# A change to a kernel

A Trainium2 kernel in Tile. Each change is traced through the code before it is run; then its result is given, and at the end why.

## The inputs

From the reference program:

~~~python
D_MODEL = 1024
BATCH = 1
SEQ = 1024
DEPTH = 2
DEC_BATCH = 8
DEC_SEQ = 8
PAST_LEN = 512
PAGE_SIZE = 128
N_META = 16
N_A_LAYERS = DEPTH // 2
N_B_LAYERS = DEPTH - N_A_LAYERS
H_A = 8
DK_A = D_MODEL // (2 * H_A)
DV_A = D_MODEL // H_A
CHUNK_A = 64
GATE_CAP = 15.0
H_B = 16
DH_B = D_MODEL // H_B
Q_BLOCK = 128
D_FF = -(-8 * D_MODEL // (3 * 256)) * 256
EPS = 1e-6
kernel_name = 'fox_mlstm_yoco_step'
_drawn_inputs = setup_inputs
def setup_inputs(seed: int = 0) -> dict:
    key = jax.random.key(seed)
    ks = jax.random.split(key, 32)
    f32 = jnp.float32
    n_pages = PAST_LEN // PAGE_SIZE
    n_phys = (DEC_BATCH * n_pages * 5) // 4
    HK, HV, HD = H_A * DK_A, H_A * DV_A, H_B * DH_B
    def nrm(k, shape, scale=1.0):
        return jax.random.normal(k, shape, f32) * scale
    def gain(k, shape):
        return 1.0 + 0.05 * jax.random.normal(k, shape, f32)
    page_table = jax.random.permutation(ks[8], n_phys)[:DEC_BATCH * n_pages].reshape(DEC_BATCH, n_pages).astype(jnp.int32)
    return {
        'x_prompt': nrm(ks[0], (BATCH, SEQ, D_MODEL)),
        'x_sample': nrm(ks[1], (DEC_BATCH, DEC_SEQ, D_MODEL)),
        'state_C': nrm(ks[2], (N_A_LAYERS, DEC_BATCH, H_A, DK_A, DV_A), 0.5),
        'state_n': nrm(ks[3], (N_A_LAYERS, DEC_BATCH, H_A, DK_A), 0.5),
        'state_m': nrm(ks[4], (N_A_LAYERS, DEC_BATCH, H_A)),
        'cache_k': nrm(ks[5], (n_phys, PAGE_SIZE, H_B, DH_B)),
        'cache_v': nrm(ks[6], (n_phys, PAGE_SIZE, H_B, DH_B)),
        'cache_logf': jax.nn.log_sigmoid(3.0 + nrm(ks[7], (n_phys, PAGE_SIZE, H_B))),
        'page_table': page_table,
        'meta_tokens': nrm(ks[9], (N_META, D_MODEL)),
        'norm_a': gain(ks[10], (N_A_LAYERS, D_MODEL)),
        'w_in_a': nrm(ks[11], (N_A_LAYERS, D_MODEL, 2 * HK + 2 * HV + 2 * H_A), D_MODEL ** -0.5),
        'b_ig_a': nrm(ks[12], (N_A_LAYERS, H_A), 0.5),
        'b_fg_a': 3.0 + nrm(ks[13], (N_A_LAYERS, H_A), 0.5),
        'mh_norm_a': gain(ks[14], (N_A_LAYERS, H_A, DV_A)),
        'w_out_a': nrm(ks[15], (N_A_LAYERS, HV, D_MODEL), HV ** -0.5),
        'norm_kv': gain(ks[16], (D_MODEL,)),
        'w_kvf': nrm(ks[17], (D_MODEL, 2 * HD + H_B), D_MODEL ** -0.5),
        'b_fg_b': 3.0 + nrm(ks[18], (H_B,), 0.5),
        'k_norm_b': gain(ks[19], (DH_B,)),
        'norm_b': gain(ks[20], (N_B_LAYERS, D_MODEL)),
        'w_qo_b': nrm(ks[21], (N_B_LAYERS, D_MODEL, HD + D_MODEL), D_MODEL ** -0.5),
        'q_norm_b': gain(ks[22], (N_B_LAYERS, DH_B)),
        'w_out_b': nrm(ks[23], (N_B_LAYERS, HD, D_MODEL), HD ** -0.5),
        'norm_ffn': gain(ks[24], (DEPTH, D_MODEL)),
        'w_gate_up': nrm(ks[25], (DEPTH, D_MODEL, 2 * D_FF), D_MODEL ** -0.5),
        'w_down': nrm(ks[26], (DEPTH, D_FF, D_MODEL), D_FF ** -0.5),
        'norm_final': gain(ks[27], (D_MODEL,)),
    }
def setup_inputs(seed=0):
    import zlib
    import numpy as np
    out = dict(_drawn_inputs(seed))
    spreads = {}
    factors = {'cache_logf': 2.945, 'norm_b': 8.0, 'q_norm_b': 8.0}
    for name, (base, spread) in spreads.items():
        noise = np.random.default_rng([zlib.crc32(name.encode()), seed]).standard_normal(out[name].shape)
        drawn = base * np.exp(spread * noise) if base else spread * noise
        out[name] = __import__('jax').numpy.asarray(drawn.astype(out[name].dtype))
    for name, factor in factors.items():
        out[name] = (out[name] * factor).astype(out[name].dtype)
    return out
~~~

## The kernel

This version passes the check below. Parts that the changes do not touch are left out, as marked.

~~~python
from contextlib import ExitStack
import concourse.bass as bass
import concourse.tile as tile
from concourse import mybir
from concourse.masks import make_identity
F32 = mybir.dt.float32
F32R = mybir.dt.float32r
I32 = mybir.dt.int32
AF = mybir.ActivationFunctionType
ALU = mybir.AluOpType
AX = mybir.AxisListType
PSUM = bass.MemoryType.PSUM
DRAM = bass.MemoryType.DRAM
P = 128
D = 1024
KT = D // P
NB, NQ = 8, 8
NS = NB * NQ
NM = 16
SEQ = 1024
T0 = NS + NM
T = T0 + SEQ
NP = NM + SEQ
TT = [(0, T0)] + [(T0 + P * i, T0 + P * (i + 1)) for i in range(SEQ // P)]
NT = len(TT)
GRP = [(0, 1, 2), (3, 4, 5), (6, 7, 8)]
TS = [(TT[g[0]][0], TT[g[-1]][1]) for g in GRP]
SL = max(b - a for a, b in TS)
HA, DK, DV = 8, 64, 128
HB, DH = 16, 64
DFF = 2816
NF = DFF // P
PAGE, NPG = 128, 4
PAST = PAGE * NPG
EPS = 1e-6
CAP = 15.0
# ... lines 37 to 42 stand in the diff
        self.n = 0
    def pool(self, name, bufs=1, **kw):
        if kw.get("space") is not DRAM:
            kw.setdefault("reuse_waits", "tile")
        return self.tc.tile_pool(name=name, bufs=bufs, **kw)
    def uid(self, s):
        self.n += 1
        return f"{s}_{self.n}"
    def mm3(self, ps, sh, sl, mh, ml, first, last):
        mm = self.nc.tensor.matmul
        mm(ps, sh, mh, start=first, stop=False)
        mm(ps, sh, ml, start=False, stop=False)
        mm(ps, sl, mh, start=False, stop=last)
    def consts(self):
        nc, I = self.nc, self.I
        c = self.ctx.enter_context(self.pool("const"))
        self.dram = self.ctx.enter_context(self.tc.tile_pool(name="scr", bufs=1, space=DRAM))
# ... lines 60 to 62 left out
        self.ones = c.tile([P, P], F32, name="ones")
        nc.vector.memset(self.ones, 1.0)
        self.eps = c.tile([P, 1], F32, name="eps")
        nc.vector.memset(self.eps, EPS)
        self.gain = c.tile([P, NG], F32, name="gain")
# ... lines 68 to 84 left out
    def load_w(self, pieces, g=None, nk=KT, keep=None):
        nc = self.nc
        n = sum(p.shape[1] for p in pieces)
        new = lambda pool, nm, dt, bufs: pool.tile([P, max(nk * n, self.wmin)], dt, name=self.uid(nm), tag=nm, bufs=bufs)[
            :, : nk * n].rearrange("p (k n) -> p k n", k=nk)
        if self.slots:
            x = self.slot
            cut = lambda t: t[:, : nk * n].rearrange("p (k n) -> p k n", k=nk)
            raw = cut(self.slots[x % 2])
            self.slot += 1
        else:
            raw = new(self.wp, "wraw", F32, self.wbufs[0])
        if self.slots and not keep:
            hi, lo = (cut(self.slots[y]) for y in (2 + x % 4, 6 + x % 4))
        else:
            pool, bufs = (keep, 1) if keep else (self.wp, self.wbufs[1])
            hi, lo = (new(pool, nm, F32R, bufs) for nm in ("whi", "wlo"))
        o = 0
        for p in pieces:
            w = p.shape[1]
            nc.sync.dma_start(raw[:, :, o : o + w], p.rearrange("(k p) n -> p k n", p=P))
            o += w
        if g is None:
            self.split(raw, hi, lo)
        else:
            for k in range(nk):
                gk = self.gain[:, g + k : g + k + 1]
                nc.scalar.activation(hi[:, k], raw[:, k], AF.Copy, scale=gk)
                nc.vector.scalar_tensor_tensor(out=lo[:, k], in0=raw[:, k], scalar=gk, in1=hi[:, k].bitcast(F32),
                                               op0=ALU.mult, op1=ALU.subtract)
        return hi, lo
    def split(self, src, hi, lo):
        self.nc.scalar.copy(hi, src)
        self.nc.vector.tensor_tensor(out=lo, in0=src, in1=hi.bitcast(F32), op=ALU.subtract)
# ... lines 119 to 134 left out
    def new_x(self, t):
        n = TS[t][1] - TS[t][0]
        self.X[t] = tuple(
            self.xp.tile([P, KT, n], F32R, name=self.uid(f"x{t}{s}"), tag=f"x{t}{s}") for s in "hl"
        )
        return self.X[t]
    def x_tile(self, i, k):
# ... lines 142 to 144 left out
        xh, xl = self.X[t]
        return xh[:, k, a:b], xl[:, k, a:b]
    def fm_cols(self, ps, wh, wl, t):
        xh, xl = self.X[t]
        for k in range(KT):
            self.mm3(ps, wh[:, k, :], wl[:, k, :], xh[:, k, :], xl[:, k, :], k == 0, k == KT - 1)
    def tm_proj(self, pieces, g, pp, tag, bufs, evac, then=None):
# ... lines 152 to 156 left out
        for i, (t0, t1) in enumerate(TT):
            m = t1 - t0
            ps = pp.tile([P, 512], F32, name=self.uid("tmps"), tag=tag, bufs=bufs)
            for k in range(KT):
                wh, wl = halves[k // 4]
                xh, xl = self.x_tile(i, k)
                self.mm3(ps[:m, :n], xh, xl, wh[:, k % 4, :], wl[:, k % 4, :], k == 0, k == KT - 1)
# ... lines 164 to 166 left out
    def add_sq(self, H, t, m, sp, x):
        nc = self.nc
        t0, t1 = TS[t]
        n = t1 - t0
        if x == 0:
            self.sums[t] = sp.tile([P, SL], F32, name=self.uid("ns"), tag="ns", bufs=2)
            nc.scalar.activation(self.sums[t][:, :n], H[t][:, m], AF.Square)
            return
        sq = sp.tile([P, SL], F32, name=self.uid("nq"), tag="nq", bufs=2)[:, :n]
# ... lines 176 to 182 stand in the diff
        ps = pp.tile([P, 512], F32, name=self.uid("nps"), tag="n")
        nc.tensor.matmul(ps[:, :n], self.ones, self.sums[t][:, :n], start=True, stop=True)
        r = sp.tile([P, SL], F32, name=self.uid("nr"), tag="nr")[:, :n]
        nc.scalar.activation(r, ps[:, :n], AF.Sqrt, scale=1.0 / D, bias=self.eps)
        for i in GRP[t]:
            yield
            rs = r[:, TT[i][0] - t0 : TT[i][1] - t0]
            nc.vector.reciprocal(rs, rs)
# ... lines 191 to 197 stand in the diff
                for k in range(2):
                    nc.vector.scalar_tensor_tensor(
                        out=y[:, k], in0=H[t][:, 2 * z + k], scalar=self.gain[:, g + 2 * z + k : g + 2 * z + k + 1],
                        in1=r, op0=ALU.mult, op1=ALU.mult)
            nc.scalar.copy(xh[:, ks, :], y)
            yield
            nc.vector.tensor_tensor(out=xl[:, ks, :], in0=y, in1=xh[:, ks, :].bitcast(F32), op=ALU.subtract)
    def run(self):
        nc, tc, I, O, ctx = self.nc, self.tc, self.I, self.O, self.ctx
        self.consts()
        self.hD = self.dram.tile([P, KT, T], F32, name="hD")
        self.X = {}
        self.wmin = 0
        self.slots = None
        cy, cb = ExitStack(), ExitStack()
        with ExitStack() as c1:
            self.xp = c1.enter_context(self.pool("x"))
            with ExitStack() as c2:
                vp = c2.enter_context(self.pool("vH"))
                vt = [vp.tile([P, 3 * HA * (DV + 1)], F32, name=f"vA{t}") for t in range(3)]
                heads = self.phase_a(vt)
                H = [v[:, : KT * (t1 - t0)].rearrange("p (k n) -> p k n", k=KT) for v, (t0, t1) in zip(vt, TS)]
                self.mlp(H, I["w_out_a"][0], 0, heads, cb)
            ys = cy.enter_context(self.pool("yS")).tile([P, KT, T0], F32, name="yS")
            self.phase_b(ys, cy.enter_context(self.pool("wg7")), cb)
            self.attend_prompt(ys)
            cy.close()
            hp = c1.enter_context(self.pool("H"))
            H = [hp.tile([P, KT, t1 - t0], F32, name=f"Ht{t}") for t, (t0, t1) in enumerate(TS)]
            self.mlp(H, I["w_out_b"][0], 1)
# ... lines 228 to 235 stand in the diff
            wp = cw.enter_context(self.pool(self.uid("slots"), side="right"))
            self.slot = 0
# ... lines 238 to 243 stand in the diff
                load = lambda e, t: e.dma_start(H[t], self.hD[:, :, TS[t][0] : TS[t][1]])
                ws = []
                for m in range(KT):
                    cut = lambda a: a[:, : KT * P].rearrange("p (k n) -> p k n", k=KT)
                    if cb:
                        raw = wp.tile([P, KT, P], F32, name=self.uid("woraw"), tag="raw", bufs=1) if m < 4 else cut(slots[m % 2])
                    else:
                        raw = cut(slots[1 - m % 2])
                    nc.sync.dma_start(raw, w[:, m * P : (m + 1) * P].rearrange("(k p) n -> p k n", p=P))
                    if (m < 4) == bool(cb):
                        both = wp.tile([P, 2, KT, P], F32R, name=self.uid("wo2"), tag="both", bufs=4)
                        ws.append((both[:, 0], both[:, 1]))
                    else:
                        ws.append((cut(slots[2 + m % 4]), cut(slots[6 + m % 4])))
                    self.split(raw, *ws[m])
                    t = m // 3
                    if m in (1, 4, 7) and (t == 0 or not heads):
                        load(nc.gpsimd if heads else nc.sync, t)
                def unit(t, m, x):
                    n = TS[t][1] - TS[t][0]
                    ps = pp.tile([P, 512], F32, name=self.uid("pops"), tag="po")
# ... lines 265 to 271 stand in the diff
                    for x in range(3):
                        unit(0, x, x)
                        for _ in range(2):
                            gate(1)
                    while gate(1):
                        pass
                    load(nc.gpsimd, 1)
                    H2 = [2]
                    for t, m in ((0, 3), (1, 0), (1, 1), (0, 4), (1, 2), (0, 5), (1, 3), (0, 6), (1, 4), (0, 7), (1, 5),
                                 (1, 6), (1, 7)):
                        unit(t, m, m)
                        if not gate(2) and H2:
                            load(nc.gpsimd, H2.pop())
                    run = (x for t in range(2) for x in norm(t))
                else:
                    for m in range(KT):
                        unit(0, m, m)
                    run = norm(0)
                    for m in range(KT):
                        unit(1, m, m)
                        next(run, None)
# ... lines 293 to 318 stand in the diff
        return f
    return deco
@_add(Net)
def load_x(self):
    nc, I = self.nc, self.I
    with self.pool("lx", bufs=2) as lp, self.pool("lxp", bufs=2, space=PSUM) as pp:
        gr = lp.tile([P, D], F32, name="gr", bufs=1)
        nc.scalar.dma_start(gr, I["norm_a"][0].partition_broadcast(P))
        for i, (t0, t1) in enumerate(TT):
            n = t1 - t0
            if i % 3 == 0:
                self.new_x(i // 3)
            xin = lp.tile([P, D], F32, name="xin", bufs=3)
# ... lines 332 to 336 left out
            xn = lp.tile([P, D], F32, name="xn")
# ... lines 338 to 344 left out
            for g in range(2):
                ks = slice(4 * g, 4 * g + 4)
# ... lines 347 to 351 left out
                xh, xl = self.X[i // 3]
# ... lines 353 to 361 left out
    nc, I, O = self.nc, self.I, self.O
# ... lines 363 to 373 left out
        self.fin = (tm, den, ssq)
# ... lines 375 to 392 left out
        pp = c3.enter_context(self.pool("ppA", bufs=2, space=PSUM))
# ... lines 394 to 432 left out
        def heads(gp, pp, tag="gh", op=None):
# ... lines 434 to 454 left out
    nc, I = self.nc, self.I
# ... lines 456 to 468 left out
        on = sp.tile([P, PAST], F32, name="cso")
        ps = pp.tile([P, 512], F32, name="csps")
        for n in range(NPG):
            nc.tensor.transpose(ps[:, n * P : n * P + P], lp[:, n].rearrange("p b h -> p (b h)"), self.ident)
        nc.scalar.activation(lt, ps, AF.Copy, scale=-1.0)
# ... lines 474 to 480 left out
    nc, I, O = self.nc, self.I, self.O
    tm, den, ssq = self.fin
    if True:
        bias = kp.tile([P, 16], F32, name="gbias")
# ... lines 485 to 593 left out
    nc, I, O = self.nc, self.I, self.O
# ... lines 595 to 597 left out
        for _ in range(n):
            next(fill, None)
    C = [kp.tile([P, 4, DV + 1], F32, name=f"C{a}") for a in range(3)]
    E = mybir.EngineType
# ... lines 602 to 606 left out
        load = lambda i: self.chunk_load(i, sets[i % 3], *args)
# ... lines 608 to 663 left out
    ps = pp.tile([P, P], F32, name="nnp", tag="cps")
# ... lines 665 to 671 left out
def chunk_load(self, i, rp, pp, kp, C, v, qkD, eD, wD, tm, eb=None):
    nc = self.nc
    t0, t1 = TT[i]
# ... lines 675 to 685 left out
    return dict(qk=qk, eb=eb, qw=qw, kw=kw)
@_add(Net)
def first_load(self, R, sp):
    nc, I = self.nc, self.I
# ... lines 690 to 703 left out
    ps = pp.tile([P, 512], F32, name="n0p", tag="sps")
# ... lines 705 to 753 left out
        ps = pp.tile([P, 2, DV + 1], F32, name=f"cp{i}{z}", tag="cps")
# ... lines 755 to 766 left out
def chunk_out(self, i, R, rp, pp, kp, C, v, qkD, eD, wD, tm, den, ssq, f, sp=None, exp=None):
# ... lines 768 to 770 left out
    at, qw = R["eb"], R["qw"]
    W = 96
    nps = []
    def done(ps, g, hs):
        hx = slice(hs[0], hs[0] + 3, 2)
        nc.vector.tensor_copy(den[:L, i, hx], ps[:L, :, DV])
        if i == 0:
            y = R["y"][g]
            nc.scalar.copy(y[:L], ps[:L, :, :DV])
            nps.append((y, hx))
        else:
            nc.scalar.copy(v(i)[:L, hx, :DV], ps[:L, :, :DV])
    new = lambda g: pp.tile([P, 2, DV + 1], F32, name=f"nps{i}{g}", tag="nps")
# ... lines 784 to 856 left out
    ps = pp.tile([P, P], F32, name="nnp", tag="cps")
# ... lines 858 to 864 left out
def norm_heads(self, t, v, rp):
# ... lines 866 to 875 left out
    nc.scalar.activation(f, f, AF.Sqrt, scale=1.0 / DV, bias=self.eps)
    yield
    nc.vector.reciprocal(f, f)
    nc.vector.tensor_tensor(out=f, in0=f, in1=rd, op=ALU.mult)
    for x, i in enumerate(GRP[t]):
        L = TT[i][1] - TT[i][0]
        nc.vector.tensor_tensor(
            out=v(i)[:L, :, :DV], in0=v(i)[:L, :, :DV], in1=f[:L, x, :].unsqueeze(2).broadcast_to([L, HA, DV]),
            op=ALU.mult)
        yield
@_add(Net)
def gate_head(self, t, h, v, og, gp, pp, tag):
    nc = self.nc
    yh, yl = self.X[t] if h else self.new_x(t)
    g0, g1 = TS[t]
    n = g1 - g0
    ps = pp.tile([P, 512], F32, name=self.uid("ghps"), tag=tag)
    for i in GRP[t]:
        t0, t1 = TT[i]
        nc.tensor.transpose(ps[:, t0 - g0 : t1 - g0], v(i)[: t1 - t0, h, :DV], self.ident[: t1 - t0, : t1 - t0])
    y = gp.tile([P, SL], F32, name=self.uid("yg"), tag="yg", bufs=3)
    nc.vector.scalar_tensor_tensor(out=y[:, :n], in0=ps[:, :n], scalar=self.gain[:, G_MH + h : G_MH + h + 1],
# ... lines 898 to 974 stand in the diff
    self.nc.scalar.dma_start(g, self.I["norm_final"].partition_broadcast(P))
    return g
@_add(Net)
def final(self, H, t, gr, sp, pools):
    nc, O = self.nc, self.O
    pp, pn = pools
    s0 = TS[t][0]
    ss = pn.tile([P, 512], F32, name=self.uid("fss"), tag="n")
    r = sp.tile([P, 3], F32, name=self.uid("fr"), tag="fr", bufs=2)
    nc.vector.memset(r, 1.0)
    tiles = [(x, i, TT[i][0], TT[i][1]) for x, i in enumerate(GRP[t])]
    turned = []
# ... lines 987 to 994 stand in the diff
            if (x, g) == (0, 1):
                for y, _, a, b in tiles:
                    nc.tensor.matmul(ss[: b - a, y : y + 1], self.sums[t][:, a - s0 : b - s0], self.ones[:, 0:1],
                                     start=True, stop=True)
                    nc.scalar.activation(r[: b - a, y : y + 1], ss[: b - a, y : y + 1], AF.Sqrt, scale=1.0 / D,
                                         bias=self.eps[: b - a])
                nc.vector.reciprocal(r, r)
            if x == 0 and g == 0:
                continue
            for xx, gg in (((0, 0), (0, 1)) if x == 0 else ((x, g),)):
# ... lines 1005 to 1017 stand in the diff
    self.value_scratch()
# ... lines 1019 to 1028 stand in the diff
                self.mm3(ps[:m, :256], xh, xl, wh[:, k % 4, :], wl[:, k % 4, :], k == 0, k == KT - 1)
            nc.scalar.copy(vs[:m, x], ps[:m, :256])
            for _ in norm:
                pass
        self.value_rows(vs, 3 * t, slice(0, 256))
@_add(Net)
def value_scratch(self):
    scr = lambda n, s: self.dram.tile(s, F32, name=n)
    self.vD = scr("vD", [NP, D])
    self.vsD = scr("vsD", [NS, D])
@_add(Net)
def value_rows(self, t, i0, cs):
    O = self.O
    n = t.shape[1]
    flat = lambda a: a.rearrange("t h d -> t (h d)")
    for po, so in ((flat(O["p_v"][0]), flat(O["s_v"].rearrange("b t h d -> (b t) h d"))), (self.vD, self.vsD)):
# ... lines 1045 to 1051 left out
def phase_b(self, ys, w7, cb):
    nc, I, O = self.nc, self.I, self.O
# ... lines 1054 to 1062 left out
    with self.pool("fb", bufs=2) as fp, self.pool("fbp", bufs=2, space=PSUM) as pp:
# ... lines 1064 to 1076 left out
        flat = lambda a: a.rearrange("t h d -> t (h d)")
# ... lines 1078 to 1096 left out
                raw = fp.tile([P, NT, 256], F32, name=self.uid("raw"), tag="raw")
                nc.gpsimd.memset(raw[NS:, 0, :], 0.0)
                ss = fp.tile([P, NT, 4], F32, name=self.uid("ss"), tag="ss")
# ... lines 1100 to 1146 left out
        w0 = gate(0)
        n = TS[0][1]
        ps = pp.tile([P, 512], F32, name="og0ps", tag="b", bufs=4)
# ... lines 1150 to 1174 left out
        with self.tc.manual_schedule(engines={mybir.EngineType.PE}):
# ... lines 1176 to 1179 left out
    self.slots = None
@_add(Net)
def forget(self, lf):
    nc, I, O = self.nc, self.I, self.O
# ... lines 1184 to 1200 left out
        on = fp.tile([HB, NP], F32, name="onB")
# ... lines 1202 to 1205 left out
        ps = pp.tile([P, 8, HB], F32, name="fgcq", tag="fg")
# ... lines 1207 to 1210 left out
def softmax_rows(self, pool, s, n, mx, cq, tag, bufs=3, divide=True):
# ... lines 1212 to 1223 left out
    nc, I, O = self.nc, self.I, self.O
# ... lines 1225 to 1228 left out
    on = sp.tile([P, NQ], F32, name="cson")
# ... lines 1230 to 1290 left out
    nc, I, O = self.nc, self.I, self.O
# ... lines 1292 to 1301 left out
        for _ in range(n):
            next(fill, None)
    def load(b):
        if b:
            self.load_page(sk, b)
        nck = s2.tile([P, PAST], F32, name=f"nck{b}", tag="nck")
        (nc.sync if b else nc.scalar).dma_start(nck, self.csE[b])
        vp = []
        for n in range(NPG):
            p = s2.tile([P, D], F32, name=f"vp{b}{n}", tag="vp", bufs=6)
            nc.sync.dma_start(p, I["cache_v"][bass.DynSlice(self.pages[b * NPG + n], 1)].rearrange(
                "a p h d -> (a p) (h d)"))
            vp.append(p)
        Q = qb[b % 2]
        for z in range(2):
            r = slice(z * 64, z * 64 + 64)
            for u in range(2):
                c = (2 * u + z) * NQ
                nc.vector.tensor_copy(Q[r, u::2, c : c + NQ], qt[r, u::2, b * NQ : (b + 1) * NQ])
        rows[b] = dict(kp=self.page.pop(b), vp=vp, nck=nck, Q=Q)
# ... lines 1322 to 1332 left out
            R["ps"] = pp.tile([P, PAST], F32, name=f"sps{b}", tag="s", bufs=1)
        for u in range(2):
            for c in range(4):
                nc.tensor.matmul(R["ps"][32 * c : 32 * c + 32, n * PAGE : (n + 1) * PAGE], R["Q"][:, 2 * c + u, :],
                                 R["kT", n][:, 2 * c + u, :], start=(u == 0), stop=(u == 1))
# ... lines 1338 to 1340 left out
        pn = R["pn"] = pp.tile([P, 512], F32, name=f"spn{b}", tag="sn", bufs=1)
# ... lines 1342 to 1346 left out
        nc.vector.tensor_tensor_reduce(out=s[:, :PAST], in0=R["ps"], in1=R["nck"], scale=1.0, scalar=NEG, op0=ALU.add,
                                       op1=ALU.max, accum_out=mx[:, 0:1])
# ... lines 1349 to 1353 left out
        s, pn = R["s"], R["pn"]
        pt = R["pt"] = s2.tile([P, 5, P], F32, name=f"ptS{b}", tag="ptS", bufs=1)
        ps = pp.tile([P, 4, P], F32, name=f"ptp{b}", tag="kt")
# ... lines 1357 to 1361 left out
    def product(b):
        R = rows[b]
        pt = R["pt"]
        po = R["po"] = pp.tile([P, 512], F32, name=f"po{b}", tag="po", bufs=1)
        for n in range(NPG + 1):
            for c in range(4):
                src, m = (R["vp"][n], P) if n < NPG else (vn, NS)
                nc.tensor.matmul(po[32 * c : 32 * c + 32, :256], pt[:m, n, 32 * c : 32 * c + 32],
                                 src[:, 256 * c : 256 * c + 256], start=(n == 0), stop=(n == NPG))
        od = s2.tile([P, 4, DH], F32, name=f"od{b}", tag="od", bufs=1)
        nc.vector.scalar_tensor_tensor(out=od, in0=po[:, :256].rearrange("p (x d) -> p x d", x=4), scalar=R["r"],
                                       in1=dm, op0=ALU.mult, op1=ALU.mult)
        o1 = R["o1"] = s2.tile([P, DH], F32, name=f"o1{b}", tag="o1", bufs=1)
        nc.vector.tensor_reduce(out=o1, in_=od.rearrange("p x d -> p d x"), op=ALU.add, axis=AX.X)
# ... lines 1376 to 1429 left out
        nm = sp.tile([P, NM], F32, name=f"nm{g}")
# ... lines 1431 to 1442 left out
        pn = pp.tile([P, 512], F32, name=f"mps{g}", tag="sn", bufs=1)
# ... lines 1444 to 1462 left out
    for _ in fill:
# ... lines 1464 to 1500 left out
        def place_k(hp, nm=None):
# ... lines 1502 to 1528 left out
        first, firstc, firsts = {}, {}, {}
# ... lines 1530 to 1532 left out
        first[1], firstc[1] = place_k(1), place_c(1)
# ... lines 1534 to 1541 left out
        first[0] = [place_k(0, "qh")]
# ... lines 1543 to 1577 left out
                    ps = [pp.tile([P, 512], F32, name=f"sp{hp}_{qb}_{c}_{z}", tag="sp", bufs=3) for z in range(2)]
# ... lines 1579 to 1693 left out
        E = mybir.EngineType
        with tc.manual_schedule(engines={E.PE, E.DVE, E.Activation, E.Pool}):
# ... lines 1696 to 1759 left out
    arrays, I, O = {}, {}, {}
# ... lines 1761 to 1763 left out
        I[name] = nc.dram_tensor(f"in_{name}", a.shape, _mybir.dt.from_np(a.dtype), kind="ExternalInput").ap()
# ... lines 1765 to 1770 left out
~~~

## The check

Each version is built for the chip and then run in the instruction-level simulator with its race detector on. The run must end, and the outputs must be finite and agree with the reference within bounds. A version can fail by a data race, a semaphore race, a deadlock, NaN or inf, wrong values, a read of memory that it has not written, or a refusal by the build. The simulator fills memory that was never written with NaN and refuses most reads of bytes that still belong to an earlier tile. Tile gives a tile its slot at its first write; tiles of one tag take their slots in the order in which the code first writes them, while other ready work may be reordered; a deadlock over slots is found when the kernel is built. The race detector takes semaphore waits and drains, with what follows from them, as order. Queue order serves between TensorE's matmuls and transposes, except in the row-tile case below; on another engine it does not order a compute instruction's write after an earlier compute instruction's read, whatever the distance. It also counts as data races, when nothing orders them, two engines on one PSUM bank and 32-partition quadrant, reads included; two matmuls from different row tiles of one tiling mode into one bank and quadrant; and two Pool instructions in which different Q7 cores both read or both write the same 16 partitions, the cores being counted from each operand's start partition. A wait on an engine's compute instruction covers its earlier compute instructions. Most reads of SBUF or PSUM bytes last written under another tensor's name are refused, padding included.

## Change 1, to the kernel above

~~~diff
--- before.py
+++ after.py
@@ -37,6 +37,83 @@
 NEG = -1.0e30
 G_A, G_F, G_KV, G_B, G_FIN, G_MH = 0, 8, 24, 32, 40, 48
 NG = 56
+class PairWeights:
+    def __init__(self, net, w, slots, H):
+        self.net, self.w = net, w
+        cut = lambda t, a=0: t[:, a : a + KT * P].rearrange("p (k n) -> p k n", k=KT)
+        flat = [h.rearrange("p k n -> p (k n)") for h in H]
+        self.raw = [(cut(slots[0]), cut(slots[1])), (cut(flat[0]), cut(flat[0], KT * P)),
+                    (cut(flat[2], 4 * SL), cut(flat[1], 2 * KT * P))]
+        self.both = [(cut(slots[2 + i]), cut(slots[6 + i])) for i in range(4)]
+    def load(self, x):
+        c0 = x % 2 * DFF + x // 2 * 2 * P
+        for i, r in enumerate(self.raw[x % 3]):
+            self.net.nc.sync.dma_start(r, self.w[:, c0 + i * P : c0 + i * P + P].rearrange("(k p) n -> p k n", p=P))
+    def split(self, x, i, to=None):
+        self.net.split(self.raw[x % 3][i], *(to or self.both[i]))
+    def sums(self, x, to=None):
+        r = self.raw[x % 3]
+        (a11, a12), (a21, a22) = ((y[:, :4], y[:, 4:]) for y in r)
+        (s2, s4), (s3, s1) = ((y[:, :4], y[:, 4:]) for y in to or r)
+        tt = self.net.nc.gpsimd.tensor_tensor
+        tt(out=s1, in0=a21, in1=a22, op=ALU.add)
+        tt(out=s3, in0=a11, in1=a21, op=ALU.subtract)
+        tt(out=s2, in0=s1, in1=a11, op=ALU.subtract)
+        tt(out=s4, in0=a12, in1=s2, op=ALU.subtract)
+    def split_sums(self, x, i, at=None):
+        self.net.split((at or self.raw[x % 3])[i], *self.both[2 + i])
+    def parts(self, x):
+        return self.both[:2], self.both[2:]
+class TwoNorms:
+    def __init__(self, net, H, g, sp, pp, Tx):
+        self.net, self.y1, self.y2, self.g, self.sp, self.pp, self.T = net, H[1], H[2], g, sp, pp, Tx
+        self.lo, self.hi = slice(0, 4), slice(4, 8)
+    def sub(self, o, a, b):
+        self.net.nc.vector.tensor_tensor(out=o, in0=a, in1=b, op=ALU.subtract)
+    def low(self, o, y, h):
+        self.sub(o, y, h.bitcast(F32))
+    def root(self):
+        net, nc = self.net, self.net.nc
+        ps = self.pp.tile([P, 512], F32, name=net.uid("nps"), tag="n")
+        nc.tensor.matmul(ps[:, :SL], net.ones, net.sums[2], start=True, stop=True)
+        self.r = self.sp.tile([P, SL], F32, name=net.uid("nr"), tag="nr")
+        nc.scalar.activation(self.r, ps[:, :SL], AF.Sqrt, scale=1.0 / D, bias=net.eps)
+    def inverse(self):
+        for x in range(3):
+            self.net.nc.vector.reciprocal(self.r[:, x * P : x * P + P], self.r[:, x * P : x * P + P])
+    def scaled(self):
+        net = self.net
+        self.x = net.new_x(2)
+        for k in range(KT):
+            net.nc.vector.scalar_tensor_tensor(out=self.y2[:, k], in0=self.y2[:, k],
+                                               scalar=net.gain[:, self.g + k : self.g + k + 1], in1=self.r,
+                                               op0=ALU.mult, op1=ALU.mult)
+    def first(self):
+        self.sub(self.y1[:, self.lo], self.y2[:, self.lo], self.y1[:, self.lo])
+        self.net.nc.scalar.copy(self.T[1][0], self.y1[:, self.lo])
+    def second(self):
+        net, nc, lo, hi, y1, y2 = self.net, self.net.nc, self.lo, self.hi, self.y1, self.y2
+        self.t2 = [net.ny(net.uid("t2")) for z in range(2)]
+        for z, t in enumerate(self.t2):
+            self.sub(t, y2[:, 4 + 2 * z : 6 + 2 * z], y1[:, 2 * z : 2 * z + 2])
+        self.sub(y2[:, lo], y2[:, hi], y2[:, lo])
+        for z, t in enumerate(self.t2):
+            nc.scalar.copy(self.T[2][0][:, 2 * z : 2 * z + 2], t)
+        nc.scalar.copy(self.x[0][:, lo], y2[:, lo])
+        for z, t in enumerate(self.t2):
+            self.low(self.T[2][1][:, 2 * z : 2 * z + 2], t, self.T[2][0][:, 2 * z : 2 * z + 2])
+        self.low(self.x[1][:, lo], y2[:, lo], self.x[0][:, lo])
+        nc.scalar.copy(self.x[0][:, hi], y2[:, hi])
+    def third(self):
+        for z, t in enumerate(self.t2):
+            ks = slice(4 + 2 * z, 6 + 2 * z)
+            self.sub(self.y1[:, ks], self.y1[:, ks], t)
+        self.net.nc.scalar.copy(self.T[4][0], self.y1[:, self.hi])
+        self.low(self.T[1][1], self.y1[:, self.lo], self.T[1][0])
+    def fourth(self):
+        self.low(self.T[4][1], self.y1[:, self.hi], self.T[4][0])
+    def fifth(self):
+        self.low(self.x[1][:, self.hi], self.y2[:, self.hi], self.x[0][:, self.hi])
 class Net:
     def __init__(self, ctx, tc, I, O):
         self.ctx, self.tc, self.nc, self.I, self.O = ctx, tc, tc.nc, I, O
@@ -176,7 +253,7 @@
         nc.scalar.activation(sq, H[t][:, m], AF.Square)
         s = self.sums[t][:, :n]
         (nc.vector if x == KT - 1 else nc.gpsimd).tensor_tensor(out=s, in0=s, in1=sq, op=ALU.add)
-    def norm_x(self, H, t, g, sp, pp):
+    def norm_x(self, H, t, g, sp, pp, inplace=False):
         nc = self.nc
         t0, t1 = TS[t]
         n = t1 - t0
@@ -191,7 +268,7 @@
         xh, xl = self.new_x(t)
         for z in range(4):
             ks = slice(2 * z, 2 * z + 2)
-            y = sp.tile([P, 2, SL], F32, name=self.uid("ny"), tag="ny", bufs=3)[:, :, :n]
+            y = H[t][:, ks] if inplace else self.ny(self.uid("ny"))[:, :, :n]
             if g is None:
                 nc.vector.tensor_tensor(out=y, in0=H[t][:, ks], in1=r.unsqueeze(1).broadcast_to([P, 2, n]), op=ALU.mult)
             else:
@@ -228,8 +305,9 @@
     def mlp(self, H, w, l, heads=None, cb=None):
         nc = self.nc
         self.sums = {}
-        with self.pool(self.uid("nsp")) as sp, self.pool(self.uid("npp"), bufs=2, space=PSUM) as pn, \
-                self.tc.manual_schedule(engines={mybir.EngineType.PE}):
+        with self.pool(self.uid("nsp")) as sp, self.pool(self.uid("npp"), bufs=2, space=PSUM) as pn:
+            self.ny = lambda nm: sp.tile([P, 2, SL], F32, name=nm, tag="ny", bufs=3)
+            self.nq = lambda nm: sp.tile([P, SL], F32, name=nm, tag="nq", bufs=2)
             if cb:
                 self.wmin = 4 * 272
             cw = cb or ExitStack()
@@ -238,6 +316,7 @@
             slots = {x: wp.tile([P, max(self.wmin, KT * P)], F32 if x < 2 else F32R, name=self.uid("slot"))
                      for x in (range(10) if cb else (*range(2, 10), 0, 1))}
             with ExitStack() as c:
+                c.enter_context(self.tc.manual_schedule(engines={mybir.EngineType.PE}))
                 gp = c.enter_context(self.pool(self.uid("gh")))
                 wp = c.enter_context(self.pool(self.uid("wo")))
                 pp = c.enter_context(self.pool(self.uid("po"), bufs=3, space=PSUM))
@@ -265,7 +344,11 @@
                     self.fm_cols(ps[:, :n], *ws[m], t)
                     nc.vector.tensor_tensor(out=H[t][:, m], in0=H[t][:, m], in1=ps[:, :n], op=ALU.add)
                     self.add_sq(H, t, m, sp, x)
-                norm = lambda t: self.norm_x(H, t, G_F + 8 * l, sp, pn)
+                    if t == 2:
+                        nc.gpsimd.dma_start(self.hD[:, m, TS[t][0] : TS[t][1]], H[t][:, m])
+                    elif x == KT - 1:
+                        nc.gpsimd.dma_start(self.hD[:, :, TS[t][0] : TS[t][1]], H[t])
+                norm = lambda t: self.norm_x(H, t, G_F + 8 * l, sp, pn, inplace=t == 1)
                 if heads:
                     gate = heads(gp, c.enter_context(self.pool("ghp", bufs=2, space=PSUM)), "gh",
                                  lambda n: sp.tile([P, 2, SL], F32, name=n, tag="ny", bufs=3)[:, 0])
@@ -293,26 +376,37 @@
                     for _ in run:
                         pass
                     run = norm(1)
-                first = []
+                weights = PairWeights(self, self.I["w_gate_up"][l], slots, H)
                 for x, m in enumerate((4, 5, 6, 7, 0, 1, 2, 3) if cb else range(KT)):
                     unit(2, m, x)
                     for _ in range(2):
                         next(run, None)
-                    if x in (3, 5):
-                        self.slots = slots
-                        first.append(self.load_w([self.I["w_gate_up"][l][:, (x == 5) * DFF : (x == 5) * DFF + P]]))
+                    if x == 3:
+                        weights.load(0)
+                    elif x == 4:
+                        weights.load(1)
+                    elif x == 5:
+                        weights.split(0, 0)
+                        weights.split(0, 1)
+                        weights.sums(0)
+                    elif x == 6:
+                        weights.split_sums(0, 0)
+                        weights.split_sums(0, 1)
                 for _ in run:
                     pass
+                weights.sums(1, weights.raw[0])
+                self.slots = slots
             with cw if not cb else ExitStack():
                 each = lambda t, m: self.add_sq(H, t, m, sp, m)
+                norm2 = lambda Tx: TwoNorms(self, H, G_F + 8 * l, sp, pn, Tx)
                 if cb:
                     def after(t):
                         nc.gpsimd.dma_start(self.hD[:, :, TS[t][0] : TS[t][1]], H[t])
                         return self.norm_x(H, t, None, sp, pn)
-                    self.ffn(H, l, first, norm(2), each, after, self.first_values)
+                    self.ffn(H, l, weights, norm2, each, after, self.first_values)
                 else:
                     fin = self.final_setup(sp)
-                    self.ffn(H, l, first, norm(2), each, None, lambda fp, pp, last: self.final(H, last, fin, sp, (pp, pn)))
+                    self.ffn(H, l, weights, norm2, each, None, lambda fp, pp, last: self.final(H, last, fin, sp, (pp, pn)))
 def _add(cls):
     def deco(f):
         setattr(cls, f.__name__, f)
@@ -898,77 +992,253 @@
                                    in1=og[:, :n], op0=ALU.mult, op1=ALU.mult)
     self.split(y[:, :n], yh[:, h, :], yl[:, h, :])
 @_add(Net)
-def ffn(self, H, l, first, begin, each, after, end):
+def ffn(self, H, l, weights, norm, each, after, end):
     nc, I = self.nc, self.I
-    wg, wd = I["w_gate_up"][l], I["w_down"][l]
-    CH = 2
-    with self.pool(f"ffn{l}", bufs=2) as fp, self.pool(f"ffnp{l}", bufs=3, space=PSUM) as pp:
-        acts = {}
-        def gate_up(f):
-            ah = fp.tile([P, T], F32R, name=f"ah{l}_{f}", tag="ah", bufs=4)
-            al = fp.tile([P, T], F32R, name=f"al{l}_{f}", tag="al", bufs=4)
-            ss = {}
-            w = dict(enumerate(first)) if f == 0 else {}
-            order = [(u, t) for u in range(2) for t in range(3)]
-            if f == 0:
-                order = [(0, 0), (0, 1), (1, 0), (1, 1), (0, 2), (1, 2)]
-            for x, (u, t) in enumerate(order):
-                for _ in range(3 if f == 0 and x in (1, 2) else 99 if f == 0 and x == 3 else 0):
-                    next(begin, None)
-                if u not in w:
-                    c0 = u * DFF + f * P
-                    w[u] = self.load_w([wg[:, c0 : c0 + P]])
-                t0, t1 = TS[t]
-                n = t1 - t0
-                ps = pp.tile([P, 512], F32, name=self.uid("fps"), tag="f")
-                self.fm_cols(ps[:, :n], *w[u], t)
-                if u == 0:
-                    s = fp.tile([P, SL], F32, name=self.uid("fs"), tag="fs", bufs=4)
-                    nc.scalar.activation(s[:, :n], ps[:, :n], AF.Silu)
-                    ss[t] = s
+    E = mybir.EngineType
+    fixed = lambda *e: self.tc.manual_schedule(engines={E.PE, *e})
+    wd = I["w_down"][l]
+    size = [b - a for a, b in TS]
+    flat = [h.rearrange("p k n -> p (k n)") for h in H]
+    hT = [self.dram.tile([P, NF, n], F32, name=f"hT{l}_{t}") for t, n in enumerate(size)]
+    with self.pool(f"ffn{l}") as fp, self.pool(f"ffnp{l}", space=PSUM) as pp:
+        Tx = {x: tuple(fp.tile([P, 4, SL], F32R, name=f"T{l}_{x}{s}") for s in "hl") for x in (2, 1, 4)}
+        fs0 = fp.tile([P, 3 * SL], F32, name=f"fs{l}")
+        fs = [fs0[:, x * SL : x * SL + SL] for x in range(3)]
+        fs += [flat[0][:, 2048 : 2048 + SL]] + [flat[2][:, a : a + SL] for a in (0, SL, 2 * SL, 3 * SL, 2560)]
+        fs += [flat[1][:, a * SL : a * SL + SL] for a in range(5)]
+        turn = [0]
+        def place():
+            turn[0] += 1
+            return fs[(turn[0] - 1) % len(fs)]
+        bank = lambda nm, tag: pp.tile([P, 512], F32, name=self.uid(nm), tag=tag, bufs=2 if tag == "f" else 4)
+        tt = nc.vector.tensor_tensor
+        add = lambda o, i, j: tt(out=o, in0=i, in1=j, op=ALU.add)
+        half = lambda w, z: tuple(y[:, 4 * z : 4 * z + 4] for y in w)
+        keep = {}
+        class Unit:
+            def __init__(u, x, a=None):
+                u.odd, u.f = x % 2, x // 2 * 2
+                b, u.s = weights.parts(x)
+                u.a = a or b
+                u.ps, u.c = {}, None
+            def product(u, b, w, x, first, tag="d"):
+                if first:
+                    u.ps[b] = bank(f"m{b}", "d")[:, :SL]
+                for k in range(4):
+                    for i, (p, q) in enumerate(((0, 0), (0, 1), (1, 0))):
+                        nc.tensor.matmul(u.ps[b], w[p][:, k], x[q][:, k], start=first and k == i == 0,
+                                         stop=k == 3 and i == 2, skip_group_check=True)
+            def done(u, t, i, o, src):
+                n = size[t]
+                if u.odd:
+                    tt(out=o[:, :n], in0=src[:, :n], in1=keep[t, i][:, :n], op=ALU.mult)
+                    nc.sync.dma_start(hT[t][:, u.f + i], o[:, :n])
                 else:
-                    s = ss[t]
-                    nc.vector.tensor_tensor(out=s[:, :n], in0=ps[:, :n], in1=s[:, :n], op=ALU.mult)
-                    self.split(s[:, :n], ah[:, t0:t1], al[:, t0:t1])
-            acts[f] = (ah, al)
-        def down(c0, c1):
-            last = c1 - c0 > 1
-            hv = [[self.load_w([wd[c * CH * P : (c + 1) * CH * P, z * 512 : z * 512 + 512]], nk=CH)
-                   for c in range(c0, c1)] for z in range(2)]
-            nk = CH * (c1 - c0)
-            steps = iter(())
-            for z0 in ((None,) if last else (0, 1)):
-                for t, (t0, t1) in enumerate(TS):
-                    for m in (range(8) if last else range(4 * z0, 4 * z0 + 4)):
-                        ms = slice((m % 4) * P, (m % 4) * P + P)
-                        ps = pp.tile([P, 512], F32, name=self.uid("dps"), tag="d")
-                        o = ps[:, : t1 - t0]
-                        for k in range(nk):
-                            wh, wl = hv[m // 4][k // CH]
-                            ah, al = acts[c0 * CH + k]
-                            self.mm3(o, wh[:, k % CH, ms], wl[:, k % CH, ms], ah[:, t0:t1], al[:, t0:t1], k == 0,
-                                     k == nk - 1)
-                        nc.vector.tensor_tensor(out=H[t][:, m], in0=H[t][:, m], in1=o, op=ALU.add)
-                        if last:
-                            each(t, m)
-                            next(steps, None)
-                            if after is None and t and m == 1:
-                                end(fp, pp, t - 1)
-                    if last and after is None:
-                        if t == 2:
-                            end(fp, pp, t)
-                    elif last:
-                        for _ in steps:
-                            pass
-                        steps = after(t)
-            if last and after:
-                end(fp, pp, steps)
-        NC = NF // CH
-        for f in range(NF):
-            gate_up(f)
-            if f >= CH and f % CH == 0 and f // CH < NC - 1:
-                down(f // CH - 1, f // CH)
-        down(NC - 2, NC)
+                    nc.scalar.activation(o[:, :n], src[:, :n], AF.Silu)
+                    keep[t, i] = o
+            def own(u, t, i):
+                return keep[t, i] if u.odd else place()
+            def w(u, i, ks=range(KT)):
+                if 0 in ks:
+                    u.ps["w", i] = bank("fps", "f")
+                ps = u.ps["w", i][:, : size[0]]
+                xh, xl = self.X[0]
+                for k in ks:
+                    self.mm3(ps, u.a[i][0][:, k], u.a[i][1][:, k], xh[:, k], xl[:, k], k == 0, k == KT - 1)
+            def w_out(u, i):
+                u.done(0, i, u.own(0, i), u.ps["w", i])
+            def m1(u):
+                u.product(1, half(u.a[0], 0), half(self.X[1], 0), True)
+            def m1_out(u, o=None):
+                u.c = place() if o is None else o
+                nc.scalar.copy(u.c, u.ps[1])
+            def m2(u):
+                u.product(1, half(u.a[0], 1), half(self.X[1], 1), False)
+            def m2_out(u):
+                u.done(1, 0, u.own(1, 0), u.ps[1])
+            def m6(u):
+                u.product(2, half(u.s[0], 0), Tx[2], True)
+            def m6_out(u):
+                add(u.c, u.c, u.ps[2])
+            def m7(u):
+                u.product(3, half(u.s[1], 0), half(self.X[2], 0), True)
+            def m7_out(u):
+                u.v = place()
+                add(u.v, u.c, u.ps[3])
+            def m5(u):
+                u.product(4, half(u.s[1], 1), Tx[1], True)
+            def m5_out(u):
+                add(u.v, u.v, u.ps[4])
+                u.done(2, 1, u.v, u.v)
+            def m4(u):
+                u.product(3, half(u.a[1], 1), Tx[4], False)
+            def m4_out(u):
+                o = place()
+                add(o, u.c, u.ps[3])
+                u.done(1, 1, o, o)
+            def m3(u):
+                u.product(4, half(u.s[0], 1), half(self.X[2], 1), False)
+            def m3_out(u):
+                add(u.c, u.c, u.ps[4])
+                u.done(2, 0, u.c, u.c)
+            def do(u, *names):
+                for n in names:
+                    i = [int(n[1])] if n[0] == "w" else []
+                    n = "w" if i else n
+                    getattr(u, n)(*i)
+                    getattr(u, n + "_out")(*i)
+        cut = lambda ts, n: [tuple(y.rearrange("p k n -> p (k n)")[:, i * 2 * SL : i * 2 * SL + 2 * SL] for y in ts)
+                             for i in range(n)]
+        NC = NF // 2
+        seq = [(t, z, c) for t in range(3) for z in range(2)
+               for c in ((*range(1, NC), 0) if (t, z) == (2, 1) else range(NC))]
+        hseq = [i for i, (t, z, c) in enumerate(seq) if z == 0 or (t, c) == (2, 0)]
+        hraw, hpart, wraw, wpart = {}, {}, {}, {}
+        def h_load(j):
+            if j < len(hseq):
+                t, z, c = seq[hseq[j]]
+                n = size[t]
+                hraw[j] = self.ny(f"hr{l}_{j}").rearrange("p k n -> p (k n)")[:, : 2 * n].rearrange("p (k n) -> p k n", k=2)
+                nc.gpsimd.dma_start(hraw[j], hT[t][:, 2 * c : 2 * c + 2])
+        def h_split(j):
+            if j < len(hseq):
+                t, z, c = seq[hseq[j]]
+                x0, x1, x2 = (cut(self.X[y], n) for y, n in ((0, 3), (1, 4), (2, 4)))
+                a = [y for x in (2, 1, 4) for y in cut(Tx[x], 2)] + x2
+                y = a[2] if z else [x0 + x1 + a[:4], a[4:] + x1 + a[:1], a[1:] + a[:1] + a[1:2]][t][c]
+                hpart[t, c] = tuple(p[:, : 2 * size[t]].rearrange("p (k n) -> p k n", k=2) for p in y)
+                self.split(hraw.pop(j), *hpart[t, c])
+        view = lambda y: y[:, : KT * P].rearrange("p (k n) -> p k n", k=2)
+        def w_load(i):
+            if i < len(seq):
+                t, z, c = seq[i]
+                wraw[i] = view((self.slots[0], self.slots[1], fs0)[i % 3])
+                nc.sync.dma_start(wraw[i], wd[2 * c * P : 2 * c * P + 2 * P, 512 * z : 512 * z + 512].rearrange(
+                    "(k p) n -> p k n", p=P))
+        def w_split(i):
+            if i < len(seq):
+                wpart[i] = tuple(view(self.slots[y + i % 4]) for y in (2, 6))
+                self.split(wraw.pop(i), *wpart[i])
+        with fixed(E.DVE, E.Activation):
+            n = norm(Tx)
+            a1 = tuple(y.rearrange("p k n -> p (k n)")[:, : KT * P].rearrange("p (k n) -> p k n", k=KT) for y in Tx[4])
+            weights.split(1, 0, a1)
+            g, u = Unit(0), Unit(1, [a1, weights.parts(1)[0][1]])
+            g.w(0, range(5))
+            n.root()
+            g.w(0, range(5, KT))
+            g.w_out(0)
+            g.do("m1")
+            n.inverse()
+            g.do("w1")
+            n.scaled()
+            g.do("m2")
+            n.first()
+            u.m1()
+            u.m1_out(self.nq(f"c{l}"))
+            n.second()
+            u.w(0)
+            u.m2()
+            n.third()
+            g.m7()
+            g.m6()
+            n.fourth()
+            g.m6_out()
+            g.m7_out()
+            g.do("m5")
+            n.fifth()
+            weights.load(2)
+            g.do("m4")
+            weights.split(1, 1)
+            weights.split_sums(1, 1, weights.raw[0])
+            g.do("m3")
+            u.w_out(0)
+            u.m2_out()
+            weights.split_sums(1, 0, weights.raw[0])
+            u.do("w1", "m6")
+            weights.split(2, 0)
+            u.do("m7", "m5", "m4")
+            weights.split(2, 1)
+            weights.sums(2)
+            weights.load(3)
+            u.do("m3")
+            weights.split_sums(2, 0)
+            weights.split_sums(2, 1)
+        with fixed():
+            for x in range(2, NF - 1):
+                if x + 2 < NF:
+                    weights.load(x + 2)
+                u = Unit(x)
+                u.do("w0", "w1", "m1", "m6", "m2")
+                weights.split(x + 1, 0)
+                u.do("m7", "m5", "m4")
+                weights.split(x + 1, 1)
+                weights.sums(x + 1)
+                if x == NF - 2:
+                    for j in range(3):
+                        h_load(j)
+                u.do("m3")
+                weights.split_sums(x + 1, 0)
+                weights.split_sums(x + 1, 1)
+        with fixed(E.DVE, E.Activation):
+            u = Unit(NF - 1)
+            w_load(0)
+            w_load(1)
+            u.do("w0", "w1", "m1")
+            h_split(0)
+            h_split(1)
+            u.do("m6", "m2")
+            w_split(0)
+            h_load(3)
+            h_load(4)
+            u.do("m7", "m5", "m4")
+            w_split(1)
+            u.do("m3")
+            for i in range(2, 5):
+                w_load(i)
+            steps, acc, pend, hj = iter(()), {}, [], 2
+            def ends(t):
+                nonlocal steps
+                steps = after(t) if after else end(fp, pp, t)
+            for i, (t, z, c) in enumerate(seq):
+                n = size[t]
+                lead, last = i % NC == 0, i % NC == NC - 1
+                wh, wl = wpart.pop(i)
+                ah, al = hpart[t, c]
+                for m in range(4):
+                    if lead:
+                        acc[m] = bank("dps", "d")
+                    o = acc[m][:, :n]
+                    ms = slice(m * P, m * P + P)
+                    for k in range(2):
+                        self.mm3(o, wh[:, k, ms], wl[:, k, ms], ah[:, k], al[:, k], lead and k == 0, last and k == 1)
+                    if last:
+                        add(H[t][:, 4 * z + m], H[t][:, 4 * z + m], o)
+                        pend.append(lambda t=t, m=4 * z + m: each(t, m))
+                        if i == len(seq) - 1:
+                            while pend:
+                                pend.pop(0)()
+                if last and z and t < 2:
+                    pend.append(lambda t=t: ends(t))
+                w_split(i + 2)
+                if i + 2 in hseq:
+                    h_split(hj)
+                    h_load(hj + 3)
+                    hj += 1
+                w_load(i + 5)
+                if i in (2, 16, 38):
+                    y = (2, 16, 38).index(i)
+                    nc.gpsimd.dma_start(H[y], self.hD[:, :, TS[y][0] : TS[y][1]])
+                next(steps, None)
+                if not last:
+                    for _ in range(2):
+                        if pend:
+                            pend.pop(0)()
+            if after:
+                end(fp, pp, after(2))
+            else:
+                for _ in end(fp, pp, 2):
+                    pass
 @_add(Net)
 def final_setup(self, sp):
     g = sp.tile([P, D], F32, name="gfin")
@@ -987,8 +1257,8 @@
     for x, i, t0, t1 in tiles:
         L = t1 - t0
         for g in range(2):
-            ps = (pn.tile([P, 512], F32, name=self.uid("fin"), tag="n") if (x, g) == (1, 1) else
-                  pp.tile([P, 512], F32, name=self.uid("fin"), tag="f"))
+            d = t == 2 and x
+            ps = pp.tile([P, 512], F32, name=self.uid("fin"), tag="d" if d else "f", bufs=4 if d else 2)
             for k in range(4):
                 nc.tensor.transpose(ps[:L, k * P : k * P + P], H[t][:, 4 * g + k, t0 - s0 : t1 - s0], self.ident)
             turned.append(ps)
@@ -1005,13 +1275,14 @@
                 _, ii, a, b = tiles[xx]
                 L = b - a
                 gs = slice(gg * 512, gg * 512 + 512)
-                o = sp.tile([P, 2, SL], F32, name=self.uid("ny"), tag="ny", bufs=3).rearrange("p k t -> p (k t)")[:, :512]
+                o = self.ny(self.uid("ny")).rearrange("p k t -> p (k t)")[:, :512]
                 nc.vector.scalar_tensor_tensor(out=o[:L], in0=turned[2 * xx + gg][:L], scalar=r[:L, xx : xx + 1],
                                                in1=gr[:L, gs], op0=ALU.mult, op1=ALU.mult)
                 if ii == 0:
                     nc.sync.dma_start(O["y_sample"].rearrange("b t d -> (b t) d")[:, gs], o[:NS])
                 else:
                     nc.sync.dma_start(O["y_prompt"][0, (ii - 1) * P : ii * P, gs], o)
+        yield
 @_add(Net)
 def first_values(self, fp, pp, norm):
     nc = self.nc
@@ -1019,10 +1290,10 @@
     w = self.I["w_kvf"]
     halves = [self.load_w([w[z * 512 : (z + 1) * 512, D : D + 256]], G_KV + 4 * z, nk=4) for z in range(2)]
     for t in range(3):
-        vs = fp.tile([P, T], F32, name=f"vf{t}", tag="ah", bufs=4)[:, :768].rearrange("p (i d) -> p i d", i=3)
+        vs = self.ny(f"vf{t}").rearrange("p k t -> p (k t)").rearrange("p (i d) -> p i d", i=3)
         for x, i in enumerate(GRP[t]):
             m = TT[i][1] - TT[i][0]
-            ps = pp.tile([P, 512], F32, name=self.uid("tmps"), tag="f")
+            ps = pp.tile([P, 512], F32, name=self.uid("tmps"), tag="f", bufs=2)
             for k in range(KT):
                 wh, wl = halves[k // 4]
                 xh, xl = self.x_tile(i, k)
~~~

### Trace

1. Hunks in order.
- `PairWeights`: three raw pairs in `slots[0..1]`, `H[0]`, and parts of `H[2]`/`H[1]`; splits into `slots[2..9]`; Pool sums.
- `TwoNorms`: norm of group 2 plus differences, in place in `H[1]`, `H[2]`, and into `Tx`.
- `norm_x`: `inplace`, otherwise `self.ny`.
- `mlp`: `ny` (tag "ny", `bufs=3`) and `nq` (`bufs=2`); `manual_schedule` narrowed to an inner block; H stored to `hD`; weight loads among the group-2 units.
- `ffn`: seven products per pair, activations to DRAM `hT`, `place()` ring of 14, `h_load`/`h_split` and `w_load`/`w_split` pipelines, down loop over 66 steps.
- `final`: tags "f"/"d", `self.ny`, now a generator. `first_values`: `self.ny`, `bufs=2`.

2. Algebra. `sums` gives s1=a21+a22, s3=a11-a21, s2=s1-a11, s4=a12-s2. In place, s1 lands on a22, s3 on a21, s2 on a11, s4 on a12, and no operand is lost before its last read. `first` gives T1=B12-B11, `second` gives T2=B22-T1 and T3=B22-B12, `third` gives B21-T2. Then c=P1+P6, v=c+P7, C22=v+P5, C21=c+(P7+P4), C12=c+(P5+P3), C11=P1+P2. These are the Winograd identities with the sign of T4 folded in, so the values are right.

3. PSUM. Tag "f" has 2 banks, "d" 4, "n" 2: eight in all. `m4` continues `ps[3]` with `start=False` after VectorE has read it. The Trainium skill, on PSUM, allows a synchronised read in mid-group, and has_written bits stay set until another first matmul in that bank. The opening takes "d" banks g1, u1, g3, g2; `g.m5` takes g1, whose `m2_out` came earlier. `u.m6` takes g2, after `g.m6_out`. No PE cycle arises here.

4. Does `load(1)` overwrite `H[0]` while `norm(0)` still reads it? `norm_x` yields 3+4=7 times. In the heads branch, 10 `next` calls precede the load at x=4, and the seventh has already formed the last y. In the other branch norm(0) ran earlier. Reads precede the write in program order, so this closes.

5. Does `a1` in `Tx[4]` survive? `split(1, 0, a1)` writes it; `u.m1`, `u.w(0)`, `u.m2` read it; then `n.third` overwrites it. `u` later uses only `a[1]`. Closed by that order.

6. `place()` ring. Pair 0 uses entries 0 to 7. Entry 3 is `flat[0][2048:2432]`, beyond raw[1] and inside 8·336=2688. Entries 4 to 7 are `flat[2]` below 1536, dead after `second`. Entry 8 is 2560:2944, first written after `fifth`. A later pair takes 6+3=9 of 14, so no kept value is overwritten. raw[2] spans `flat[2]` 1536:2560 and `flat[1]` 2048:3072, disjoint from all entries.

7. Weight buffers, x=2: `load(4)` goes to raw[1], last read by `split(1,1)` and `sums(1)`. x=10: `load(12)` goes to raw[0], last read by `split_sums(9,·)`. x=20: no load, `split(21,·)`. Each `both[i]` is rewritten after the products that read it.

8. `hpart` places. t=0: three pieces of X[0] (2304 of 2688), four of X[1], four of Tx. t=1: `a[4:]` is six, X[1] four, one more. t=2: `a[1..9]`, `a[0]`, `a[1]`. For t=2, c=10 takes `a[1]`, which held c=0; hence c=0 is reloaded at step 65 into `a[2]`, last read at step 55. No live part is overwritten.

9. Slots of tag "ny". Loads 0, 1, 2 run at x=20; then `h_split(0)`, `h_split(1)`, `h_load(3)`, `h_load(4)`. Outstanding: 2, 3, 4, all three buffers. Each later turn does `h_split(hj)` then `h_load(hj + 3)`, so three stay outstanding again. Among themselves these advance: load hj+3 takes the slot that split hj frees.

10. Who else takes "ny" meanwhile? For l=0, step 21 appends four `each` and `ends(0)` to `pend`. Step 22 pops two, step 23 two, step 24 pops `ends(0)`, so `steps = after(0)` is `norm_x(H, 0, None, sp, pn)`, not in place. `next(steps)` at 25 reaches the first yield; 26 and 27 do a reciprocal each; 28 does the third, then `new_x(0)` and `y = ... self.ny(...)`, written by `nc.vector.tensor_tensor`.

11. State at step 28. `i + 2` = 30 is in `hseq` as j=19: `h_split(19)`, then `h_load(22)` (t=2, c=0, which exists). Tiles 20, 21, 22 hold the three slots. Then y wants a fourth. The next release is of tile 20, whose `h_split(20)` is written at step 29. Its second half is `self.nc.vector.tensor_tensor(out=lo, in0=src, ...)`, a VectorE read of tile 20.

12. Can VectorE run that split before y? The whole down loop sits under `with fixed(E.DVE, E.Activation)`, that is `manual_schedule` for PE, DVE and Activation, which holds these engines to code order. The y write stands ahead of the split of 20 on DVE. So y waits for tile 20's release, the release waits for a DVE instruction behind y. That is a cycle. Could load 22 give way? It was first written before y, and tiles of one tag take slots in that order; even its absence in flight would not let y overtake it.

13. Would the l=1 half meet the same? There `ends(0)` makes `final` a generator; its `o = self.ny(...)` is written on DVE at step 25 while three loaded tiles wait for later splits. The same cycle stands there.

14. Remaining places. `hT` reads follow their writes in program order: c=10 is loaded after unit 21. `H[y]` reloads at 2, 16, 38 precede their first adds at steps 10, 32, 54. Added SBUF: Tx 6·6144 plus fs 4608 = 41472 bytes, against 8·4416 plus 4·1536 = 41472 before; no growth. The Pool operands are SBUF F32 and legal.

15. Weighing: data flow, banks and buffers hold throughout. The one fault is the "ny" tag, three buffers all kept by prefetched activations while a norm tile asks for a fourth ahead of the freeing split in a fixed DVE order. It does not depend on timing, and a slot deadlock is found when the kernel is built. The forecast is a deadlock; the remaining doubt is how strictly the manual schedule binds DVE.

Verdict before the run: it deadlocks (chance of passing: 14 in 100).

### Result

The version deadlocked.

~~~text
DeadlockException: Deadlock detected!
Tile ny_593_10361 (needed by I-10362, InstTensorTensor from kernel.py::273) is waiting for a slot of tag 'ny' of pool 'nsp_303' (bufs=3); all of that tag's slots are held by hr0_20_10291, hr0_21_10323, hr0_22_10355.
If the tiles on a line above must be live at the same time, raise bufs= for their tag or give some of them another tag.
  line 2038, in kernel: with tile.TileContext(nc) as tc:
~~~

## Trying a fix

Steps 9 to 12 found this fault: `ny_593_10361` is the norm's `y`, written at `kernel.py::273`, and `hr0_20`, `hr0_21`, `hr0_22` are the three prefetched tiles filling `bufs=3`. Holding only two prefetched tiles leaves one slot for `y` or `o` without enlarging SBUF.

~~~diff
--- before.py
+++ after.py
@@ -1191,5 +1191,4 @@
             w_split(0)
             h_load(3)
-            h_load(4)
             u.do("m7", "m5", "m4")
             w_split(1)
@@ -1224,5 +1223,5 @@
                 if i + 2 in hseq:
                     h_split(hj)
-                    h_load(hj + 3)
+                    h_load(hj + 2)
                     hj += 1
                 w_load(i + 5)
~~~

Inside the down loop only tiles hj and hj+1 now wait for their splits, so the third slot passes between the norm tiles in layer 0 and the `o` tiles of `final` in layer 1. Each of those is freed by work already written ahead of the next one. Every load is still issued once, before its split, and no space is added. The remaining risk is a second fault in the large change that the build stopped short of. Chance of passing: 73 in 100.

The patched version passed the check.

The patched version passes, so the check found no second fault in the change; it was not run on a chip. For the check the patch cures the fault: both layers' down loops keep a third `ny` slot for `y` or `o`. It gives up one load of prefetch depth and adds no wait elsewhere by hand. The two edits were run together, so neither is proven alone, and layer 1's failing form was not run.

## Why change 1 failed

The deciding rule comes from the message and from the check's description: a new tile of a tag gets its slot at its first write, and waits while all `bufs` slots are held. An engine held to code order cannot run a later freeing instruction first. Before the change the down loop prefetched nothing through `ny`; its tiles there were freed by work written ahead of the next first write.

On a chip. The build stops while the instructions are being ordered, so no program exists and nothing reaches a chip.

The trace in hindsight. The trace's forecast was right, and by the real cause. Steps 9 to 12 decided it: the tiles predicted as holders are exactly those in the message, and the waiting instruction is the VectorE multiply into `y` in `norm_x`. One number in step 8 is off: the reload that step 65 reads is split into `a[2]` at step 63, not 65; that is still after step 55, so its conclusion stands. Step 12 inferred from the name that `manual_schedule` holds engines to code order; the result fits that but does not print it. Step 13's second site, `final` taking `ny` at step 25 of layer 1, was not run in its failing form; the patched version leaves a slot there too, through the same two edits.

To carry over. When a change prefetches through a shared tile tag, count the tiles held between steps against `bufs`, and check each other user of the tag whose first write must come before the instruction that frees a slot, here by the code order of one engine; an order that follows from data or from slots can close the same cycle.
